# A change to a kernel

A Trainium2 kernel in raw Bass. Each change is traced through the code before it is run; then its result is given, and at the end why.

## The inputs

From the reference program:

~~~python
D_MODEL = 2048
BATCH = 1
SEQ = 256
DEPTH = 1
N_MEM = 256
BRANCH_W = 1024
N_BRANCH = 3
CHUNK = 128
SG_GROUPS = 8
SG_GROUP_W = BRANCH_W // SG_GROUPS
SSM_GROUP_W = 16
SSM_GROUPS = BRANCH_W // SSM_GROUP_W
SSM_STATE = 64
XA_HEADS = 4
XA_HEAD_DIM = BRANCH_W // XA_HEADS
N_IN = 7 * BRANCH_W + N_BRANCH * D_MODEL
EPS = 1e-6
DT_MIN = 1e-3
DT_MAX = 1e-1
EIG_CLIP = 1e-4
N_MIXERS = 2
GRID_W = 64
N_HEADS = 16
HEAD_DIM = D_MODEL // N_HEADS
WIN_H_MAX = 8
WIN_W = 16
CONV_WIDTH = 31
D_FF = 4 * D_MODEL
N_CONV_LAYERS = (DEPTH + N_MIXERS - 1) // N_MIXERS
N_NA_LAYERS = DEPTH // N_MIXERS
NORM_EPS = 1e-5
_drawn_inputs = setup_inputs
def setup_inputs(seed=0):
    out = dict(first_inputs(seed))
    for name, value in second_inputs(seed + 1).items():
        if name != "x":
            out[name + "_2"] = value
    return out
def setup_inputs(seed=0):
    import zlib
    import numpy as np
    out = dict(_drawn_inputs(seed))
    spreads = {}
    factors = {'mem_norm_g': 8.0,
     'sg_ln_g': 18.998,
     'sg_ln_b': 64.0,
     'ssm_a_re': 64.0,
     'ssm_a_im': 27.88,
     'ssm_log_dt': 28.112,
     'ssm_b_re': 38.296,
     'ssm_b_im': 38.296,
     'ssm_c_re': 37.992,
     'ssm_c_im': 38.536,
     'glu_w': 16.614,
     'glu_b': 64.0,
     'norm_mix_g_2': 6.061,
     'norm_ffn_g_2': 3.997,
     'final_norm_g_2': 7.809,
     'conv_b_pw1_2': 6.134,
     'conv_b_dw_2': 10.161,
     'conv_ln_g_2': 5.571,
     'conv_ln_b_2': 6.591,
     'conv_b_pw2_2': 4.078,
     'sg_b': 3.342}
    for name, (base, spread) in spreads.items():
        noise = np.random.default_rng([zlib.crc32(name.encode()), seed]).standard_normal(out[name].shape)
        drawn = base * np.exp(spread * noise) if base else spread * noise
        out[name] = __import__('jax').numpy.asarray(drawn.astype(out[name].dtype))
    for name, factor in factors.items():
        out[name] = (out[name] * factor).astype(out[name].dtype)
    return out
~~~

## The kernel

This version passes the check below. Parts that the changes do not touch are left out, as marked.

~~~python
import math
from contextlib import ExitStack
import numpy as np
import concourse.bass as bass
from concourse import mybir
F32 = mybir.dt.float32
F32R = mybir.dt.float32r
I32 = mybir.dt.int32
ALU = mybir.AluOpType
ACT = mybir.ActivationFunctionType
AX = mybir.AxisListType.X
T = 256
RAW, WN = 7, 4
# ... lines 14 to 17 left out
for _name, _w in (("pre", 16), ("memg", 16), ("post", 16), ("glub", 8), ("d", 8), ("mix", 16), ("ffn", 16),
                  ("fin", 16), ("bpw1", 32), ("bdw", 16), ("lng", 16), ("lnb", 16), ("bpw2", 16),
# ... lines 20 to 23 left out
class Job:
    def __init__(self, stage, t, kind, name, idx, nch):
        self.stage, self.t, self.kind, self.name, self.idx, self.nch = stage, t, kind, name, idx, nch
        self.banks, self.before, self.members = [], [], ()
        self.end = self.half = self.comb = self.evac = self.col = self.grp = 0
        self.tells = False
NEAR_S5 = ("au", "ag", "g0", "b0", "xg", "g2", "b2", "g1", "glu")
def plan():
    steps, jobs = [], []
    counts = {"half": 0, "comb": 0, "evac": 0, "grp": 0}
    held = [None] * 4
    b = 0
    def group(*members):
        nonlocal b
        for j in members:
            nb = 3 if j.stage in NEAR_S5 else 4
            for _ in range(2 if j.kind == "M" else 1):
                j.banks.append(b % nb)
                j.before.append(held[b % nb])
                held[b % nb] = j
                b = b % nb + 1
            if j.kind == "W":
                counts["comb"] += 1
                j.comb = counts["comb"]
# ... lines 48 to 54 stand in the diff
        for i in range(members[0].nch):
            for j in members:
                steps.append((j, i))
                j.end = len(steps)
    def together(stage, name, members, per, kpc):
# ... lines 60 to 63 left out
        for n, j in enumerate(members):
            if n % per == 0:
                bb = b % 4
                b = bb + 1
                j.before.append(held[bb])
            j.banks.append(bb)
            j.col = n % per * 256
            held[bb] = j
            if j.kind == "W":
                counts["comb"] += 1
                j.comb = counts["comb"]
            else:
                counts["evac"] += 1
                j.evac = counts["evac"]
# ... lines 78 to 141 left out
ON_PE = (4, 7, 10, 13, 14, 15)
ON_DVE = [t for t in range(16) if t not in ON_PE]
STEP, JOBS = plan()
NC = len(STEP)
# ... lines 146 to 149 left out
AT = {(j.stage, j.t): j for j in JOBS}
def end(stage, t):
    return AT[stage, t].end
def first(stage, t=0):
# ... lines 154 to 178 left out
    def wait_ge(self, sem, v):
        if self.seen.get(id(sem), 0) < v:
            self.e.wait_ge(sem, v)
            self.seen[id(sem)] = v
    def own(self):
        self.n += 1
        return 1
# ... lines 186 to 189 left out
def taps_plan():
# ... lines 191 to 213 left out
    for c in range(P1, end("gt", 15)):
        for j in ENDED.get(c, ()):
            if j.stage != "gt" or j.t not in ON_DVE:
                continue
            d = ON_DVE.index(j.t)
            while d >= 4 and d - 4 not in done:
                batch(("before", c))
            have = d + 1
        batch(c)
    while lanes or nxt < len(ON_DVE):
        batch("rest")
    return at
# ... lines 226 to 232 stand in the diff
HIGH_POST = range(POST + 3, POST + 11)
LN2 = P1_END
LAST_PAD = end("gt", 15)
HIGH_LN = range(LN2 + 4, LN2 + 10)
# ... lines 237 to 239 left out
def _build(nc, a, out, ctx):
    def sem(name):
        return ctx.enter_context(nc.semaphore(name))
# ... lines 243 to 247 left out
    o_raw, o_wh = 0, RAW * 4 * K1
    o_H = (RAW + WN) * 4 * K1
# ... lines 250 to 256 left out
    raw = at("raw", o_raw, RAW * CH).rearrange("p (s n) -> p s n", s=RAW)
    wl = at("wl", o_raw, RAW * CH, F32R).rearrange("p (s n) -> p s n", s=RAW)
# ... lines 259 to 266 left out
    Mf = tiles("Mf", o_M, 16)
# ... lines 268 to 304 left out
    F1 = tiles("F1", o_YB, 16)
    fold = [tiles(f"fold{i}", o_F + (8 + 4 * i) * K1, 4) for i in range(2)]
    wide = [at(f"wide{i}", o_F + i * 1152, 288) for i in range(6)]
    shifted = [at(f"shifted{i}", o_YA + i * 4 * 284 * 4, 4 * 284).rearrange("p (g x) -> p g x", g=4) for i in range(6)]
    xt = at("xt", o_M, 4096).rearrange("p (h n) -> p h n", h=2)
    finB = at("finB", o_YB, 2048)
    unseen = [at(f"unseen{h}", o_F + (20 + 2 * h) * K1, 512) for h in range(2)]
# ... lines 312 to 317 stand in the diff
    hp0 = HiLo(Yr[:, 0:32, :], 16)
    hp = HiLo(Hr, 16)
    mp = HiLo(Yr[:, 0:32, :], 16)
# ... lines 321 to 335 left out
    mA = keep[0]
    rows_sq = st[:, 18:26].rearrange("p (h g) -> p h g", h=2)
    rows_part, rows_r = st[:, 26:28], st[:, 28:30]
    def cv(name, i=0):
        off = C_OFF[name][0] + i
        return cst[:, off:off + 1]
# ... lines 342 to 351 left out
    s_raw = [sem(f"s_raw{i}") for i in range(RAW)]
# ... lines 353 to 356 left out
    s_v, s_a, s_p = sem("s_v"), sem("s_a"), sem("s_p")
    s_hi, s_low_v, s_low_g, s_mm = sem("s_hi"), sem("s_low_v"), sem("s_low_g"), sem("s_mm")
    s_half, s_comb, s_evac = sem("s_half"), sem("s_comb"), sem("s_evac")
# ... lines 360 to 380 left out
    s_psq, s_f0, s_fsq, s_xsq = sem("s_psq"), sem("s_f0"), sem("s_fsq"), sem("s_xsq")
    s_psum, s_fsum, s_xfp, s_xsum = sem("s_psum"), sem("s_fsum"), sem("s_xfp"), sem("s_xsum")
    s_mx, s_h1h, s_h1l = sem("s_mx"), sem("s_h1h"), sem("s_h1l")
    s_grp, s_unit, s_dg, s_wide, s_xf15 = sem("s_grp"), sem("s_unit"), sem("s_dg"), sem("s_wide"), sem("s_xf15")
    s_wdw, s_hb, s_pad, s_conv = sem("s_wdw"), sem("s_hb"), sem("s_pad"), sem("s_conv")
    s_zero, s_fold = sem("s_zero"), sem("s_fold")
    s_away = sem("s_away")
    s_shift = [sem(f"s_shift{i}") for i in range(3)]
    s_piv, s_mA, s_ctr, s_lsq, s_lnm = sem("s_piv"), sem("s_mA"), sem("s_ctr"), sem("s_lsq"), sem("s_lnm")
    s_lneps, s_lnroot, s_lns, s_lsil, s_cph, s_cpl = (sem("s_lneps"), sem("s_lnroot"), sem("s_lns"), sem("s_lsil"),
                                                      sem("s_cph"), sem("s_cpl"))
    s_h2h, s_h2l, s_fq, s_fqs = sem("s_h2h"), sem("s_h2l"), sem("s_fq"), sem("s_fqs")
    s_hm, s_hidh, s_hidl = sem("s_hm"), sem("s_hidh"), sem("s_hidl")
    s_first = sem("s_first")
    s_tx, s_xt, s_oq, s_fin, s_fin_a = sem("s_tx"), sem("s_xt"), sem("s_oq"), sem("s_fin"), sem("s_fin_a")
    def kept(j):
        return None if j.kind == "C" else {"au": scr[2 * j.t % 4], "ag": scr[(2 * j.t + 1) % 4], "g0": scr[j.t % 4], "xg": scr[j.t % 4],
                "g2": scr[j.t % 2], "b2": scr[2 + j.t % 2], "g1": Xf[:, j.t % 16, :], "glu": scr[j.t % 4],
                "bg": scr[j.t % 4], "b1": scr[j.t % 4], "bx": uT[:, j.t % 8, :], "q": qT[:, j.t % 8, :],
                "k": KT[:, j.t % 8, :], "b0": Mf[:, j.t % 16, :], "out": scrB[j.t % 2], "a": scrB[2 * j.t % 8],
                "gt": scrB[(2 * j.t + 1) % 8], "up": scrB[j.t % 8]}[j.stage]
    def done(w, j):
        if j.grp:
            w.wait_ge(s_grp, j.grp)
        else:
            w.wait_ge(s_mm, j.end)
    def of(j):
        return bank[j.banks[0]][:, j.col:j.col + T]
    def slot(t):
        return bank[4 + t % 2][:, 0:T]
    def conv_done(w, ts):
        w.wait_ge(s_conv, sum(t <= max(ts) for t in ON_DVE))
        for t in ON_PE:
            if t in ts:
                w.wait_ge(s_evac, AT["cv", t].evac)
    def sync(e):
        w = Waits(e)
# ... lines 418 to 430 stand in the diff
                    "(g c) x -> c g x", g=4)[:, :, r:r + 284]).then_inc(s_shift[i % 3], 16)
        e.dma_start(cst[:, 0:16], a["cst"][:, 0:16]).then_inc(s_cst0, 16)
        e.dma_start(Xf[:, 0:4, :], a["xT"][:, 0:4, :]).then_inc(s_x[0], 16)
        chunk(0)
        e.dma_start(Xf[:, 4:8, :], a["xT"][:, 4:8, :]).then_inc(s_x[1], 16)
        chunk(1)
        chunk(2)
        e.dma_start(Xf[:, 8:12, :], a["xT"][:, 8:12, :]).then_inc(s_x[2], 16)
        chunk(3)
        e.dma_start(Xf[:, 12:16, :], a["xT"][:, 12:16, :]).then_inc(s_x[3], 16)
        for c in range(4, RAW):
# ... lines 442 to 453 stand in the diff
            if j is not None and j.t in ON_PE and j.t < 14:
                shift(j.t)
            if c in (1, 3, 5, 7):
                i = c // 2
                e.dma_start(Mf[:, 4 * i:4 * i + 4, :], a["memT"][:, 4 * i:4 * i + 4, :]).then_inc(s_mem[i], 16)
# ... lines 459 to 480 left out
    def gpsimd(e):
        w = Waits(e)
        def low(c):
# ... lines 484 to 490 left out
            e.tensor_tensor(wl[:, c % RAW, :], raw[:, c % RAW, :], wh[:, c % WN, :].bitcast(F32),
                            ALU.subtract).then_inc(s_low_g, 1)
# ... lines 493 to 515 left out
        for c in range(1, NC):
# ... lines 517 to 525 left out
            if c == P1 + 10:
                w.wait_ge(s_mx, 16)
                for i in range(6):
                    e.memset(wide[i], 0.0).then_inc(s_zero, 1)
# ... lines 530 to 533 left out
    def scalar(e):
        w = Waits(e)
        def high(c):
            if c in PLAIN:
                return
            w.wait_ge(s_raw[c % RAW], 16 * (c // RAW + 1))
            if c >= WN:
                w.wait_ge(s_mm, c - WN + 1)
            e.activation(wh[:, c % WN, :], raw[:, c % RAW, :], ACT.Copy).then_inc(s_hi, 1)
# ... lines 543 to 545 left out
        def norm_across(n, dst):
            w.wait_ge(s_rb, n)
            e.activation(dst, bank[7][:, 0:T], ACT.Copy, scale=2048.0).then_inc(s_rstd, 1)
        def half(j, dst, **kw):
            w.wait_ge(s_mm, j.end)
            e.activation(dst, bank[j.banks[0]][:, T:2 * T], ACT.Copy, **kw).then_inc(s_half, 1)
        def gated(j, n, pair, **kw):
# ... lines 553 to 556 left out
            e.activation(pair.hi[:, j.t, :], s, ACT.Copy, **kw).then_inc(s_gh, 1)
        def evac(j):
# ... lines 559 to 564 left out
            elif j.stage == "av":
                w.wait_ge(s_mm, j.end)
                w.wait_ge(s_ml, 8)
                for i in range(2):
                    e.activation(vn[:, i, t * 512:t * 512 + 512], bank[j.banks[i]], ACT.Copy,
                                 accum_out=sums[:, i, t:t + 1]).then_inc(s_evac, 1)
# ... lines 571 to 573 left out
            elif j.stage == "v":
                w.wait_ge(s_mm, j.end)
                w.wait_ge(s_z, 4)
                for i in range(2):
                    e.activation(Vn[:, i, t * 512:t * 512 + 512], bank[j.banks[i]], ACT.Copy).then_inc(s_evac, 1)
# ... lines 579 to 582 left out
            elif j.stage == "ag":
# ... lines 584 to 586 left out
                w.wait_ge(s_mm, end("v", 1))
# ... lines 588 to 650 left out
            elif j.stage == "a":
                done(w, j)
                w.wait_ge(s_rstd, 4)
                if t >= 4:
                    w.wait_ge(s_pad, t - 3)
                e.activation(kept(j), of(j), ACT.Identity, bias=cv("bpw1", t)).then_inc(s_evac, 1)
            elif j.stage == "gt":
                done(w, j)
                w.wait_ge(s_hb, 1)
                if t >= 4:
                    w.wait_ge(s_pad, t - 3)
                e.activation(of(j) if t >= 14 else kept(j), of(j), ACT.Tanh, scale=0.5,
# ... lines 663 to 671 stand in the diff
                             bias=cv("bdw", t)).then_inc(s_evac, 1)
            elif j.stage == "p2":
                if t == 0:
                    e.preload_act_table(ACT.Sqrt)
                w.wait_ge(s_comb, j.comb)
                e.activation(h2.hi[:, t, :], Xf[:, t, :], ACT.Copy, scale=cv("ffn", t)).then_inc(s_h2h, 1)
# ... lines 678 to 680 left out
            elif j.stage == "up":
# ... lines 682 to 688 left out
                w.wait_ge(s_mm, FFN + 64 * q)
                e.activation(hid.hi[:, t % 16, :], kept(j), ACT.Copy).then_inc(s_hidh, 1)
            elif j.stage == "dn" and t >= 12:
                g = t - 12
                w.wait_ge(s_hidl, 64)
                for h in range(2):
                    w.wait_ge(s_evac, j.evac - 1 + h)
# ... lines 696 to 705 left out
        def softmax(c):
# ... lines 707 to 713 left out
            elif i < 10 and i % 5 == 4:
                w.wait_ge(s_tr, n + 1)
                w.wait_ge(s_mm, end("v", 1))
                e.activation(pT[:, :, s * 128:s * 128 + 128], bank[7][:, 256:512].rearrange("p (m t) -> p m t", m=2),
                             ACT.Copy).then_inc(s_pt, 1)
            elif i >= 10:
                n = 2 * h + i - 10
                w.wait_ge(s_pv, n + 1)
                e.activation(qT[:, n, :], bank[7][:, 0:T], ACT.Copy).then_inc(s_o, 1)
        def norm_v(c):
# ... lines 724 to 735 left out
            elif c in (LN_V + 4, LN_V + 5):
                i = c - LN_V - 4
                w.wait_ge(s_vrstd, 2)
                e.activation(vn[:, i, :], vn[:, i, :], ACT.Copy, scale=stat[:, 4 * i + 2:4 * i + 3]).then_inc(s_vn, 1)
        def gelu(c):
# ... lines 741 to 751 left out
            elif i == 4:
                w.wait_ge(s_gy, t + 1)
                w.wait_ge(s_mm, end("b0", 15))
                e.activation(gp.hi[:, t, :], uT[:, t, :], ACT.Copy, scale=0.5).then_inc(s_gph, 1)
        def out_first(t):
            j = AT["out", t]
# ... lines 758 to 761 left out
            e.activation(F0[:, t, :], kept(j), ACT.Copy, scale=cv("post", t)).then_inc(s_f0, 1)
# ... lines 763 to 767 left out
        def post(c):
            j = AT["out", 15]
# ... lines 770 to 773 left out
            e.activation(scrB[5], kept(j), ACT.Square, scale=cv("post", 15)).then_inc(s_fsq, 1)
            root(3, st[:, 0:2])
            e.activation(F0[:, 15, :], kept(j), ACT.Copy, scale=cv("post", 15)).then_inc(s_f0, 1)
            root(4, st[:, 4:6])
            e.preload_act_table(ACT.Tanh)
            for t in range(16):
                w.wait_ge(s_mx, t + 1)
                w.wait_ge(s_mm, c)
# ... lines 782 to 793 stand in the diff
            e.preload_act_table(ACT.Silu)
            high(LN2 + 3)
            for n, (t0, nt) in enumerate(NORMED):
# ... lines 797 to 800 left out
                for t in range(t0, t0 + nt):
                    e.activation(val[:, t - t0, :], Mf[:, t, :], ACT.Silu, scale=cv("lng", t),
                                 bias=cv("lnb", t)).then_inc(s_lsil, 1)
                w.wait_ge(s_lsil, t0 + nt)
                e.activation(cp.hi[:, t0:t0 + nt, :], val, ACT.Copy).then_inc(s_cph, 1)
                if n >= 3:
                    high(LN2 + 1 + n)
        e.preload_act_table(ACT.Sqrt)
        for i in range(4):
            for t in range(4 * i, 4 * i + 4):
                w.wait_ge(s_cst0, 16)
                w.wait_ge(s_x[i], 16)
                e.activation(hp0.hi[:, t, :], Xf[:, t, :], ACT.Copy, scale=cv("pre", t)).then_inc(s_x0h, 1)
            for c in ((0,), (1, 2), (3, 4), ())[i]:
                high(c)
        for c in range(1, NC + 1):
# ... lines 817 to 819 left out
            if c in (end("gt", 1), LAST_PAD):
# ... lines 821 to 832 left out
            if c - 1 in X_N[0:8]:
                u = 2 * X_N.index(c - 1)
                w.wait_ge(s_xn, u // 2 + 1)
                e.activation(hp.hi[:, u:u + 2, :], Xf[:, u:u + 2, :], ACT.Copy).then_inc(s_hh, 1)
            if MEM_SQ <= c < MEM_SQ + 4:
# ... lines 838 to 840 left out
                e.activation(sq0[:, 4 * i:4 * i + 4, :], Mf[:, 4 * i:4 * i + 4, :], ACT.Square).then_inc(s_xq, 1)
# ... lines 842 to 845 left out
            if MEM_N + 1 <= c < MEM_N + 9:
                u = 2 * (c - MEM_N - 1)
                w.wait_ge(s_mn, u // 2 + 1)
                w.wait_ge(s_mm, end("q", 7))
                e.activation(mp.hi[:, u:u + 2, :], Mf[:, u:u + 2, :], ACT.Copy).then_inc(s_mh, 1)
# ... lines 851 to 864 left out
            if j is not None:
                t = j.t
                w.wait_ge(s_mg, 32 + t + 1)
                w.wait_ge(s_mm, end("glu", 7))
                e.activation(mgp.hi[:, t, :], Mf[:, t, :], ACT.Copy, scale=0.5).then_inc(s_mgh, 1)
# ... lines 870 to 880 left out
                post(c)
            if c in (PIVOT + 2, NEXT + 1):
                conv_squares(0 if c == PIVOT + 2 else 1)
# ... lines 884 to 891 stand in the diff
                root(5, keep[1])
            if FFN + 6 < c <= FFN + 22 and (c - FFN) % 2 == 1:
                n = (c - FFN - 7) // 2
                w.wait_ge(s_tx, n + 1)
                e.activation(xt[:, n % 2, n // 2 * 512:n // 2 * 512 + 512], bank[4 + n % 3], ACT.Copy).then_inc(s_xt, 1)
        w.wait_ge(s_fin_a, 2)
        e.dma_start(out[:, 1, 0:1024], xt[:, 1, 0:1024]).then_inc(s_out, 16)
    def vector(e):
        w = Waits(e)
        def low(c):
# ... lines 902 to 904 left out
            e.tensor_tensor(wl[:, c % RAW, :], raw[:, c % RAW, :], wh[:, c % WN, :].bitcast(F32),
                            ALU.subtract).then_inc(s_low_v, 1)
# ... lines 907 to 930 left out
        def scaled(i, buf, gname, r, s_scaled, s_high, pair, s_low):
# ... lines 932 to 935 left out
            if i >= 2:
                u = 2 * i - 4
                w.wait_ge(s_high, i - 1)
                e.tensor_tensor(pair.lo[:, u:u + 2, :], buf[:, u:u + 2, :], pair.hi[:, u:u + 2, :].bitcast(F32),
                                ALU.subtract).then_inc(s_low, 1)
        def add_half(j, dst):
            w.wait_ge(s_half, j.half)
            e.tensor_tensor(dst, dst, bank[j.banks[0]][:, 0:T], ALU.add).then_inc(s_comb, 1)
# ... lines 944 to 947 left out
        def gated(j, n, other, pair, scale=None):
# ... lines 949 to 953 left out
            if scale is None:
                e.tensor_tensor(pair.lo[:, j.t, :], s, pair.hi[:, j.t, :].bitcast(F32), ALU.subtract).then_inc(s_gl, 1)
            else:
                e.scalar_tensor_tensor(pair.lo[:, j.t, :], s, scale, pair.hi[:, j.t, :].bitcast(F32), ALU.mult,
                                       ALU.subtract).then_inc(s_gl, 1)
        def evac(j):
# ... lines 960 to 988 left out
            elif j.stage in ("b2", "b1"):
# ... lines 990 to 997 left out
                e.tensor_tensor(Mf[:, t, :], Mf[:, t, :], kept(j), ALU.add).then_inc(s_mg, 1)
# ... lines 999 to 1003 left out
            elif j.stage == "glu":
                add_half(j, kept(j))
                w.wait_ge(s_comb, j.comb)
                e.tensor_scalar(kept(j), kept(j), cv("glub", t), 0.5, ALU.add, ALU.mult).then_inc(s_glb, 1)
# ... lines 1008 to 1016 left out
            elif j.stage == "gt":
                if t == 0:
                    e.tensor_scalar(hb, cvs("bpw1")[:, 16:32], 0.5, None, ALU.mult).then_inc(s_hb, 1)
                taps(("before", j.end))
                if t < 15:
                    w.wait_ge(s_evac, j.evac)
                if t in ON_PE:
                    w.wait_ge(s_zero, ON_PE.index(t) + 1)
                    pad = wide[ON_PE.index(t)]
                else:
                    d = ON_DVE.index(t)
# ... lines 1028 to 1032 left out
                if t == 15:
                    taps("rest")
                    centre(2)
                    centre(3)
                    w.wait_ge(s_ctr, 3)
                    w.wait_ge(s_fold, 1)
                    e.tensor_tensor(fold[0], fold[0], Mf[:, 8:12, :], ALU.add).then_inc(s_fold, 1)
# ... lines 1040 to 1046 stand in the diff
                    e.tensor_tensor(fold[1], fold[1], F1[:, 8:12, :], ALU.add).then_inc(s_fold, 1)
                    w.wait_ge(s_fold, 7)
                    w.wait_ge(s_lsq, 4)
                    fold_to_one(1, F1, 7)
                    low(j.end + 3)
            elif j.stage == "p2":
                done(w, j)
                e.scalar_tensor_tensor(Xf[:, t, :], bk[:, 0:T], cv("bpw2", t), Xf[:, t, :], ALU.add,
# ... lines 1055 to 1059 left out
                e.scalar_tensor_tensor(h2.lo[:, t, :], Xf[:, t, :], cv("ffn", t), h2.hi[:, t, :].bitcast(F32), ALU.mult,
                                       ALU.subtract).then_inc(s_h2l, 1)
                w.wait_ge(s_fq, t + 1)
                if t == 0:
                    e.tensor_scalar(keep[0], scrB[0], 1.0, None, ALU.mult).then_inc(s_fqs, 1)
                else:
                    w.wait_ge(s_fqs, t)
                    e.tensor_tensor(keep[0], keep[0], scrB[t % 8], ALU.add).then_inc(s_fqs, 1)
            elif j.stage == "up":
# ... lines 1069 to 1072 left out
                e.tensor_tensor(s, s, keep[1], ALU.mult).then_inc(s_v, w.own())
# ... lines 1074 to 1077 left out
                e.tensor_tensor(hid.lo[:, t % 16, :], s, hid.hi[:, t % 16, :].bitcast(F32),
                                ALU.subtract).then_inc(s_hidl, 1)
            elif j.stage == "dn":
# ... lines 1081 to 1085 left out
                w.wait_ge(s_mm, j.end)
                w.wait_ge(s_xt, 8)
                for h in range(2):
                    x = xt[:, h, g * 512:g * 512 + 512]
                    e.tensor_tensor(x, x, bank[j.banks[h]], ALU.add).then_inc(s_evac, 1)
# ... lines 1091 to 1100 left out
        def last_half(j, h):
            if h == 0:
                w.wait_ge(s_first, 1)
            else:
                w.wait_ge(s_mm, j.end)
            x, row_r = xt[:, h, 1536:2048], rows_r[:, h:h + 1]
            e.tensor_tensor(x, x, bank[j.banks[h]], ALU.add).then_inc(s_evac, 1)
# ... lines 1108 to 1133 left out
        def vexp(dst, x, t1, t2):
# ... lines 1135 to 1150 left out
            for i, c in enumerate((1 / 720, 1 / 120, 1 / 24, 1 / 6, 0.5, 1.0)):
                w.wait_ge(s_v, w.n)
                e.scalar_tensor_tensor(dst, dst, c, x, ALU.add, ALU.mult).then_inc(s_v, w.own())
                if i == 0:
                    e.tensor_tensor(t1, t1, t2, ALU.subtract).then_inc(s_v, w.own())
# ... lines 1156 to 1197 left out
        def s5_scales():
# ... lines 1199 to 1216 left out
            e.tensor_tensor(V(15), V(15), V(0), ALU.subtract).then_inc(s_v, w.own())
# ... lines 1218 to 1234 left out
            e.tensor_tensor(Cs[:, 0, :, :], Cs[:, 0, :, :], ct[:, 1, :, :], ALU.subtract).then_inc(s_v, w.own())
# ... lines 1236 to 1238 left out
            e.scalar_tensor_tensor(Cs[:, 1, :, :], Cs[:, 1, :, :], -1.0, ct[:, 0, :, :], ALU.mult,
                                   ALU.subtract).then_inc(s_s5, 1)
        def s5_main(c):
# ... lines 1242 to 1254 left out
            elif i == 2:
                w.wait_ge(s_m, n + 1)
                e.tensor_tensor(wm1[:, 0, :], wm1[:, 0, :], wm2[:, 1, :], ALU.add).then_inc(s_v, w.own())
                e.tensor_tensor(wm1[:, 1, :], wm1[:, 1, :], wm2[:, 0, :], ALU.subtract).then_inc(s_v, w.own())
# ... lines 1259 to 1264 left out
            elif i == 4:
# ... lines 1266 to 1270 left out
                else:
                    w.wait_ge(s_mm, end("v", 1))
# ... lines 1273 to 1275 left out
        def s5_out(t):
# ... lines 1277 to 1280 left out
            e.tensor_tensor(uT[:, t, :], uT[:, t, :], bank[6][:, T:2 * T], ALU.subtract).then_inc(s_s5y, 1)
        def gelu(c):
# ... lines 1283 to 1293 left out
            elif i == 4:
                w.wait_ge(s_gph, t + 1)
                w.wait_ge(s_gy, t + 1)
                e.scalar_tensor_tensor(gp.lo[:, t, :], y, 0.5, gp.hi[:, t, :].bitcast(F32), ALU.mult,
                                       ALU.subtract).then_inc(s_gpl, 1)
        def norm_v(c):
            if c == LN_V:
                w.wait_ge(s_evac, AT["av", 1].evac)
# ... lines 1302 to 1355 left out
        def out_first(t):
            w.wait_ge(s_psq, t + 1)
            if t == 0:
                e.tensor_scalar(keep[0], scrB[2], 1.0, None, ALU.mult).then_inc(s_psum, 1)
            else:
                w.wait_ge(s_psum, t)
                e.tensor_tensor(keep[0], keep[0], scrB[2 + t % 2], ALU.add).then_inc(s_psum, 1)
        def out_second(t):
# ... lines 1364 to 1369 left out
            if t == 0:
                e.tensor_scalar(keep[2], scrB[6], 1.0, None, ALU.mult).then_inc(s_xfp, 1)
            else:
                e.tensor_tensor(keep[2], keep[2], scrB[6], ALU.add).then_inc(s_xfp, 1)
# ... lines 1374 to 1382 left out
        def post(c):
# ... lines 1384 to 1422 left out
            for t in range(16):
                w.wait_ge(s_wide, 2)
                if t >= 2:
                    w.wait_ge(s_h1l, t - 1)
                w.wait_ge(s_v, w.n)
                e.scalar_tensor_tensor(slot(t), Xf[:, t, :], cv("mix", t), bank[7][:, T:2 * T], ALU.mult,
                                       ALU.mult).then_inc(s_mx, 1)
# ... lines 1430 to 1432 left out
                w.wait_ge(s_mx, t + 1)
                w.wait_ge(s_h1h, t + 1)
                e.tensor_tensor(h1.lo[:, t, :], slot(t), h1.hi[:, t, :].bitcast(F32),
                                ALU.subtract).then_inc(s_h1l, 1)
# ... lines 1437 to 1439 left out
        def taps(c):
            for lane, d, j in TAPS.get(c, ()):
# ... lines 1442 to 1444 left out
                if j == 0:
                    w.wait_ge(s_wdw, 1)
                    w.wait_ge(s_pad, t + 1)
                    if d >= 2:
                        w.wait_ge(s_conv, d - 1)
                    e.tensor_scalar(ac, pad[:, 0:T], wj, cv("bdw", t), ALU.mult, ALU.add).then_inc(s_v, w.own())
                    lane_at[lane] = w.n
                else:
                    w.wait_ge(s_v, lane_at[lane])
                    if j < 30:
                        e.scalar_tensor_tensor(ac, pad[:, j:j + T], wj, ac, ALU.mult, ALU.add).then_inc(s_v, w.own())
                        lane_at[lane] = w.n
                    else:
# ... lines 1458 to 1463 stand in the diff
            w.wait_ge(s_fold, n + 1)
            e.tensor_tensor(f[:, 0, :], f[:, 0, :], f[:, 1, :], ALU.add).then_inc(s_fold, 1)
            w.wait_ge(s_fold, n + 2)
            w.wait_ge(s_ctr, 4)
            e.tensor_tensor(f[:, 0, :], f[:, 0, :], src[:, 12, :], ALU.add).then_inc(s_fold, 1)
        def centre(n):
# ... lines 1470 to 1483 stand in the diff
            e.tensor_tensor(mm, m, m, ALU.mult).then_inc(s_v, w.own())
            w.wait_ge(s_v, w.n)
            e.scalar_tensor_tensor(rs, sq, 1e-5, mm, ALU.add, ALU.subtract).then_inc(s_lneps, 1)
# ... lines 1487 to 1492 left out
            across(mr, 2, s_dg)
            low(LN2 + 2)
            def times(n):
# ... lines 1496 to 1503 stand in the diff
                t0, nt = NORMED[n]
                w.wait_ge(s_cph, n + 1)
                e.tensor_tensor(cp.lo[:, t0:t0 + nt, :],
                                bank[4 + n % 2][:, 0:nt * T].rearrange("p (n t) -> p n t", n=nt),
                                cp.hi[:, t0:t0 + nt, :].bitcast(F32), ALU.subtract).then_inc(s_cpl, 1)
            times(0)
            for n, (t0, nt) in enumerate(NORMED):
                f = Mf[:, t0:t0 + nt, :]
                w.wait_ge(s_v, w.n)
                w.wait_ge(s_wide, 4)
                e.tensor_tensor(f, f, row(bank[7][:, T:2 * T]).broadcast_to((128, nt, T)),
                                ALU.subtract).then_inc(s_lns, 1)
# ... lines 1516 to 1521 left out
        for i in range(4):
            for t in range(4 * i, 4 * i + 4):
                w.wait_ge(s_x0h, t + 1)
                e.scalar_tensor_tensor(hp0.lo[:, t, :], Xf[:, t, :], cv("pre", t), hp0.hi[:, t, :].bitcast(F32),
                                       ALU.mult, ALU.subtract).then_inc(s_x0l, 1)
# ... lines 1527 to 1530 left out
        for c in range(1, NC + 1):
# ... lines 1532 to 1577 left out
            if j is not None:
# ... lines 1579 to 1581 left out
                e.scalar_tensor_tensor(mgp.lo[:, t, :], Mf[:, t, :], 0.5, mgp.hi[:, t, :].bitcast(F32), ALU.mult,
                                       ALU.subtract).then_inc(s_mgl, 1)
# ... lines 1584 to 1595 left out
            if c == POST:
                post(c)
                e.tensor_scalar(cvs("wdw"), cvs("wdw"), 0.5, None, ALU.mult).then_inc(s_wdw, 1)
            if P1 <= c <= P1_END:
# ... lines 1600 to 1617 stand in the diff
                rstd(5, keep[1], 1e-5)
    def tensor(e):
        w = Waits(e)
        ACTS = {"bx": (hp0, s_x0l, 1, 0), "q": (hp0, s_x0l, 1, 0), "av": (hp, s_hl, 2, 0), "k": (mp, s_ml, 2, 0),
# ... lines 1622 to 1624 left out
                "out": (mgp, s_mgl, 1, 0), "p1g": (h1, s_h1l, 1, 0), "a": (h1, s_h1l, 1, 0), "gt": (h1, s_h1l, 1, 0), "p2g": (cp, s_cpl, 0, 0),
# ... lines 1626 to 1634 left out
        def chunk(c):
            j, i = STEP[c]
            pair, s_act, per, n0 = ACTS.get(j.stage, (None,) * 4)
            n0 = j.t // 4 * 16 if j.stage == "dn" else n0
            if i == 0:
# ... lines 1640 to 1647 stand in the diff
            s, r = c % WN, c % RAW
            first_part, last_part = i == 0, i == j.nch - 1
            if j.kind != "W":
                low_there(c)
            if j.kind == "G":
                ins = chunk_for_all(j, i, s, r, pair, s_act, per)
            elif j.kind == "M":
                for kk in range(2):
# ... lines 1656 to 1659 left out
                    for h in range(2):
                        xh = pair.hi[:, k, h * 128:h * 128 + 128]
                        xl = pair.lo[:, k, h * 128:h * 128 + 128]
                        dst = bank[j.banks[h]]
# ... lines 1664 to 1666 left out
            elif j.kind == "W":
                dst = bank[j.banks[0]]
# ... lines 1669 to 1689 left out
            ins.then_inc(s_mm, 1)
        def last_chunks():
            j, (pair, s_act, per, n0) = STEP[NC - 1][0], ACTS["dn"]
            for h in range(2):
                for c in range(NC - 4, NC):
                    s, r, i = c % WN, c % RAW, STEP[c][1]
                    low_there(c)
                    for kk in range(2):
# ... lines 1698 to 1703 left out
                        dst = bank[j.banks[h]]
                        e.matmul(dst, xh, rh, start=False, stop=False)
                        e.matmul(dst, xh, rl, start=False, stop=False)
                        ins = e.matmul(dst, xl, rh, start=False, stop=c == NC - 1 and kk == 1)
                    if h == 1:
                        ins.then_inc(s_mm, 1)
                if h == 0:
                    ins.then_inc(s_first, 1)
        def chunk_for_all(lead, i, s, r, pair, s_act, per):
            n = len(lead.members)
            for kk in range(lead.kpc):
                k = lead.kpc * i + kk
                w.wait_ge(s_act, ready(per, k))
                for m, j in enumerate(lead.members):
                    if k == 0:
# ... lines 1719 to 1726 stand in the diff
                    if j.kind == "W":
                        both = bank[j.banks[0]]
                        e.matmul(both.rearrange("p (h t) -> p h t", h=2), lh, pair.both[:, :, k, :], start=a, stop=z,
                                 skip_group_check=True)
# ... lines 1731 to 1758 left out
        def bu(tt):
            w.wait_ge(s_u, tt + 1)
            w.wait_ge(s_bc, 64)
            w.wait_ge(s_evac, AT["v", 1].evac)
# ... lines 1763 to 1781 left out
        def softmax(c):
            h, i = divmod(c - ATT, 12)
            n, s = 2 * h + i // 5, i // 5
            if i < 10 and i % 5 == 0:
                w.wait_ge(s_comb, AT["k", 7].comb)
# ... lines 1787 to 1801 left out
            elif i >= 10:
                n = 2 * h + i - 10
                w.wait_ge(s_evac, AT["v", 1].evac)
# ... lines 1805 to 1810 left out
        def taps(c, j):
            w.wait_ge(s_raw[c % RAW], 16 * (c // RAW + 1))
            w.wait_ge(s_shift[j.idx % 3], 64 * (j.idx // 3 + 1))
            for m in range(8):
                for g in range(4):
                    n = 32 * (8 * g + m)
                    ins = e.matmul(bank[j.banks[0]][32 * g:32 * g + 32, 0:T], raw[:, c % RAW, n:n + 32],
                                   shifted[j.idx][:, g, 4 * m:4 * m + T], start=m == 0, stop=m == 7)
            ins.then_inc(s_mm, 1)
# ... lines 1820 to 1824 left out
        def sums_conv():
            w.wait_ge(s_mA, 1)
            w.wait_ge(s_fold, 6)
            stats(fold[0][:, 0, :], 0, first_part=True)
            w.wait_ge(s_fold, 10)
            stats(fold[1][:, 0, :], 2)
        def norm_conv():
            w.wait_ge(s_fold, 11)
# ... lines 1833 to 1841 stand in the diff
            w.wait_ge(s_dg, 4)
            e.matmul(bank[7][:, T:2 * T], unit, dg[:, 2:4, :], start=True, stop=True).then_inc(s_wide, 1)
        for c in range(NC):
# ... lines 1845 to 1899 left out
            if c == PIVOT:
                conv_done(w, range(4))
                w.wait_ge(s_eps, 4)
                sum_of(7, Mf, range(4), first_part=True, last_part=True).then_inc(s_piv, 1)
# ... lines 1904 to 1910 left out
            if FFN + 6 <= c < FFN + 22 and (c - FFN) % 2 == 0:
                n = (c - FFN - 6) // 2
                w.wait_ge(s_comb, AT["p2", 15].comb)
# ... lines 1914 to 1940 left out
def kernel(**x):
# ... lines 1942 to 2005 left out
    aps = {k: nc.dram_tensor(f"in_{k}", v.shape, mybir.dt.from_np(v.dtype), kind="ExternalInput").ap()
           for k, v in arrays.items()}
    aps["padded"] = nc.dram_tensor("padded", (6, 128, 288), F32).ap()
# ... lines 2009 to 2013 left out
~~~

## The check

Each version is built for the chip and then run in the instruction-level simulator with its race detector on. The run must end, and the outputs must be finite and agree with the reference within bounds. A version can fail by a data race, a semaphore race, a deadlock, NaN or inf, wrong values, a read of memory that it has not written, or a refusal by the build. The simulator fills memory that was never written with NaN and refuses most reads of bytes that still belong to an earlier tile.

## Change 1, to the kernel above

~~~diff
--- before.py
+++ after.py
@@ -48,7 +48,7 @@
                 if j.stage not in ("p2", "dn"):
                     counts["half"] += 1
                     j.half = counts["half"]
-            else:
+            elif j.kind != "C" or j.t < 13:
                 counts["evac"] += len(j.banks)
                 j.evac = counts["evac"]
             jobs.append(j)
@@ -226,7 +226,7 @@
 TAPS = taps_plan()
 PIVOT, NEXT = end("gt", 8) + 2, end("gt", 12) + 2
 OUT, FFN = first("out"), first("up")
-CENTRED = ((0, 4), (4, 4), (8, 4), (12, 1), (13, 2), (15, 1))
+CENTRED = ((0, 4), (4, 4), (8, 4), (12, 1), (13, 1), (14, 1), (15, 1))
 NORMED = ((0, 1), (1, 1)) + tuple((t, 2) for t in range(2, 16, 2))
 NORMED_FOR = [next(n + 1 for n, (t, nt) in enumerate(NORMED) if t <= k < t + nt) for k in range(16)]
 POST = end("out", 15)
@@ -312,6 +312,7 @@
     extra = [at(f"extra{i}", o_F + (33 + i) * K1, T) for i in range(2)]
     keep = [at(f"keep{i}", o_F + 16 * K1 + i * K1, T) for i in range(4)]
     scrB = [at(f"scrB{i}", o_F + 20 * K1 + i * K1, T) for i in range(8)]
+    pivot = keep[1:4]
     dg = at("dg", o_F + 35 * K1, 512).rearrange("p (n t) -> p n t", n=4)
     unit = at("unit", o_F + 37 * K1, 128)
     bank = [ctx.enter_context(nc.psum_tensor(f"bank{i}", [128, 512], F32))[:, :] for i in range(8)]
@@ -418,13 +419,10 @@
         def chunk(c):
             j, i = STEP[c]
             e.dma_start(raw[:, c % RAW, :], a[j.name][j.idx, i, :, :]).then_inc(s_raw[c % RAW], 16)
-        def shift(t, between=()):
+        def shift(t):
             i = ON_PE.index(t)
             w.wait_ge(s_pad, t + 1)
             e.dma_start(a["padded"][i, :, :], wide[i]).then_inc(s_away, 16)
-            for c in between:
-                w.wait_ge(s_mm, c - RAW + 1)
-                chunk(c)
             w.wait_ge(s_away, 16 * (i + 1))
             for r in range(4):
                 e.dma_start(shifted[i][32 * r:32 * r + 32, :, :], a["padded"][i, :, :].rearrange(
@@ -442,12 +440,7 @@
             chunk(c)
         e.dma_start(cst[:, 16:NCONST], a["cst"][:, 16:NCONST]).then_inc(s_cst, 16)
         for c in range(1, NC + 1):
-            if c == LAST_PAD - 2:
-                shift(14)
-            if c == LAST_PAD:
-                shift(15, between=(LN2 + 1,))
-                chunk(LN2 + 2)
-            if c + RAW - 1 < NC and c not in (LAST_PAD - 2, LAST_PAD - 1):
+            if c + RAW - 1 < NC:
                 w.wait_ge(s_mm, c)
                 chunk(c + RAW - 1)
             j = ended(c - 2, "gt")
@@ -663,9 +656,14 @@
                              bias=hb[:, t:t + 1]).then_inc(s_evac, 1)
                 if t == 15:
                     e.preload_act_table(ACT.Sqrt)
+                    w.wait_ge(s_pad, 16)
+                    for g in range(4):
+                        o = 32 * g
+                        e.activation(shifted[5][o:o + 32, g, :], wide[5][o:o + 32, g:g + 284],
+                                     ACT.Copy).then_inc(s_shift[2], 4)
                     conv_squares(2)
                     conv_squares(3)
-            elif j.stage == "cv":
+            elif j.stage == "cv" and t < 13:
                 w.wait_ge(s_mm, j.end)
                 w.wait_ge(s_h1l, 16)
                 e.activation(Mf[:, t, :], bank[j.banks[0]][:, 0:T], ACT.Identity, scale=0.5,
@@ -782,12 +780,21 @@
                 e.activation(h1.hi[:, t, :], slot(t), ACT.Copy).then_inc(s_h1h, 1)
                 if t % 2 == 1:
                     high(c + 3 + t // 2)
+        def shift_away(t):
+            w.wait_ge(s_pad, t + 1)
+            e.dma_start(a["padded"][ON_PE.index(t), :, :], wide[ON_PE.index(t)]).then_inc(s_away, 16)
+        def shift_back(t):
+            i = ON_PE.index(t)
+            w.wait_ge(s_away, 16 * (i + 1))
+            for r in range(4):
+                e.dma_start(shifted[i][32 * r:32 * r + 32, :, :], a["padded"][i, :, :].rearrange(
+                    "(g c) x -> c g x", g=4)[:, :, r:r + 284]).then_inc(s_shift[i % 3], 16)
         def conv_squares(n):
             t0, nt = CENTRED[n]
             w.wait_ge(s_ctr, n + 1)
             e.activation(F1[:, t0:t0 + nt, :], Mf[:, t0:t0 + nt, :], ACT.Square).then_inc(s_lsq, 1)
         def norm_conv():
-            conv_squares(5)
+            conv_squares(6)
             high(LN2 + 2)
             w.wait_ge(s_lneps, 1)
             e.activation(st[:, 10:12], st[:, 10:12], ACT.Sqrt).then_inc(s_lnroot, 1)
@@ -884,8 +891,12 @@
             if c == PIVOT:
                 w.wait_ge(s_piv, 1)
                 e.activation(mA, bank[7][:, 0:T], ACT.Copy, scale=4.0).then_inc(s_mA, 1)
-            if c == LN2 - 1:
-                conv_squares(4)
+            if c == end("gt", 14) + 1:
+                shift_away(14)
+            if c == end("gt", 14) + 2:
+                shift_back(14)
+            if c in (LN2 - 2, LN2 - 1):
+                conv_squares(4 if c == LN2 - 2 else 5)
             if c == LN2:
                 norm_conv()
             if c == FFN + 3:
@@ -1040,7 +1051,16 @@
                     w.wait_ge(s_evac, j.evac)
                 e.scalar_tensor_tensor(pad[:, 15:271], of(j) if t >= 14 else kept(j), 1.0, kept(AT["a", t]), ALU.add,
                                        ALU.mult).then_inc(s_pad, 1)
+                if t == 14:
+                    fold_early()
                 if t == 15:
+                    w.wait_ge(s_pad, 16)
+                    for r in range(4):
+                        for g in range(4):
+                            if g != r:
+                                e.tensor_scalar(shifted[5][32 * r:32 * r + 32, g, :],
+                                                wide[5][32 * g:32 * g + 32, r:r + 284], 1.0, None,
+                                                ALU.mult).then_inc(s_shift[2], 4)
                     w.wait_ge(s_fold, 3)
                     fold_to_one(0, Mf, 3)
                     w.wait_ge(s_lsq, 3)
@@ -1458,6 +1478,12 @@
                         w.wait_ge(s_h1l, t + 1)
                         e.scalar_tensor_tensor(Mf[:, t, :], pad[:, j:j + T], wj, ac, ALU.mult,
                                                ALU.add).then_inc(s_conv, 1)
+        def fold_early():
+            w.wait_ge(s_ctr, 2)
+            w.wait_ge(s_mx, 16)
+            e.tensor_tensor(fold[0], Mf[:, 0:4, :], Mf[:, 4:8, :], ALU.add).then_inc(s_fold, 1)
+            w.wait_ge(s_lsq, 2)
+            e.tensor_tensor(fold[1], F1[:, 0:4, :], F1[:, 4:8, :], ALU.add).then_inc(s_fold, 1)
         def fold_to_one(i, src, n):
             f = fold[i]
             e.tensor_tensor(f[:, 0:2, :], f[:, 0:2, :], f[:, 2:4, :], ALU.add).then_inc(s_fold, 1)
@@ -1470,14 +1496,22 @@
             t0, nt = CENTRED[n]
             m = Mf[:, t0:t0 + nt, :]
             w.wait_ge(s_mA, 1)
+            if t0 >= 13:
+                j = AT["cv", t0]
+                w.wait_ge(s_mm, j.end)
+                w.wait_ge(s_h1l, 16)
+                w.wait_ge(s_v, w.n)
+                e.scalar_tensor_tensor(Mf[:, t0, :], bank[j.banks[0]][:, 0:T], 0.5, pivot[t0 - 13], ALU.mult,
+                                       ALU.subtract).then_inc(s_ctr, 1)
+                return
             conv_done(w, range(t0, t0 + nt))
             e.tensor_tensor(m, m, row(mA).broadcast_to((128, nt, T)), ALU.subtract).then_inc(s_ctr, 1)
         def norm_conv():
             m, sq = st[:, 14:16], st[:, 16:18]
             mm, rs, mr = st[:, 8:10], st[:, 10:12], st[:, 12:14]
-            w.wait_ge(s_lsq, 5)
+            w.wait_ge(s_lsq, 6)
             e.tensor_tensor(fold[1][:, 1, :], F1[:, 13, :], F1[:, 14, :], ALU.add).then_inc(s_fold, 1)
-            centre(5)
+            centre(6)
             w.wait_ge(s_lnm, 1)
             e.tensor_scalar(st[:, 14:18], bank[7][:, 0:4], 1.0, None, ALU.mult).then_inc(s_v, w.own())
             w.wait_ge(s_v, w.n)
@@ -1496,8 +1530,8 @@
                 t0, nt = NORMED[n]
                 f = Mf[:, t0:t0 + nt, :]
                 w.wait_ge(s_wide, 3)
-                w.wait_ge(s_ctr, 6)
-                w.wait_ge(s_lsq, 6)
+                w.wait_ge(s_ctr, 7)
+                w.wait_ge(s_lsq, 7)
                 e.tensor_tensor(f, f, row(bank[6][:, 0:T]).broadcast_to((128, nt, T)),
                                 ALU.mult).then_inc(s_v, w.own())
             def low_part(n):
@@ -1600,18 +1634,16 @@
                 taps(c)
             if c in (PIVOT + 1, NEXT):
                 centre(0 if c == PIVOT + 1 else 1)
+            if c == NEXT:
+                for t in (13, 14, 15):
+                    e.tensor_scalar(pivot[t - 13], mA, cv("bdw", t), None, ALU.subtract).then_inc(s_v, w.own())
+            if c == LN2 - 2:
+                centre(4)
             if c == LN2 - 1:
-                centre(4)
-                w.wait_ge(s_ctr, 5)
+                centre(5)
+                w.wait_ge(s_ctr, 6)
                 w.wait_ge(s_fold, 6)
                 e.tensor_tensor(fold[0][:, 1, :], Mf[:, 13, :], Mf[:, 14, :], ALU.add).then_inc(s_fold, 1)
-            if c == NEXT + 2:
-                w.wait_ge(s_ctr, 2)
-                w.wait_ge(s_mx, 16)
-                e.tensor_tensor(fold[0], Mf[:, 0:4, :], Mf[:, 4:8, :], ALU.add).then_inc(s_fold, 1)
-            if c == NEXT + 3:
-                w.wait_ge(s_lsq, 2)
-                e.tensor_tensor(fold[1], F1[:, 0:4, :], F1[:, 4:8, :], ALU.add).then_inc(s_fold, 1)
             if c == LN2:
                 norm_conv()
             if c == FFN + 3:
@@ -1640,8 +1672,10 @@
                 for before in j.before:
                     if before is not None and before.kind == "W":
                         w.wait_ge(s_comb, before.comb)
+                    elif before is not None and before.evac:
+                        w.wait_ge(s_evac, before.evac)
                     elif before is not None:
-                        w.wait_ge(s_evac, before.evac)
+                        w.wait_ge(s_ctr, before.t - 8)
             if j.kind == "C":
                 taps(c, j)
                 return
@@ -1719,8 +1753,10 @@
                         for before in j.before:
                             if before is not None and before.kind == "W":
                                 w.wait_ge(s_comb, before.comb)
+                            elif before is not None and before.evac:
+                                w.wait_ge(s_evac, before.evac)
                             elif before is not None:
-                                w.wait_ge(s_evac, before.evac)
+                                w.wait_ge(s_ctr, before.t - 8)
                     o = (kk * n + m) * 128
                     lh, ll = wh[:, s, o:o + 128], wl[:, r, o:o + 128]
                     a, z = k == 0 and j.col == 0, k == 15
@@ -1833,9 +1869,9 @@
             stats(fold[0][:, 1, :], 0)
             w.wait_ge(s_fold, 12)
             stats(fold[1][:, 1, :], 2)
-            w.wait_ge(s_ctr, 6)
+            w.wait_ge(s_ctr, 7)
             stats(Mf[:, 15, :], 0)
-            w.wait_ge(s_lsq, 6)
+            w.wait_ge(s_lsq, 7)
             stats(F1[:, 15, :], 2).then_inc(s_lnm, 1)
             w.wait_ge(s_dg, 3)
             e.matmul(bank[6][:, 0:T], unit, dg[:, 0:2, :], start=True, stop=True).then_inc(s_wide, 1)
~~~

### Trace

1. The diff in order.
 - `plan`: kind "C" jobs with t >= 13 no longer count in `evac`; their `j.evac` stays 0.
 - `CENTRED`: (13,2) splits into (13,1) and (14,1), so there are seven entries.
 - `pivot = keep[1:4]`: a new name on old bytes.
 - `sync`: `shift` loses `between`; the calls for t = 14 and 15 and the two skipped chunk loads go.
 - ACT, gt 15: four copies `wide[5]` -> `shifted[5]`, each adding 4 to `s_shift[2]`; "cv" evacuation only for t < 13.
 - ACT: `shift_away(14)` and `shift_back(14)` issue DMAs that add to `s_away` and `s_shift[1]`; `conv_squares` is renumbered.
 - DVE: twelve copies into `shifted[5]`, `fold_early` after gt 14, `centre` from PSUM for t >= 13, pivots at NEXT, new counts for `s_lsq` and `s_ctr`.
 - PE: bank reuse waits `s_ctr >= before.t - 8` where `evac` is 0; `stats` waits of 7.

2. Uncounted evacuations. Could a wait for cv 13..15 become empty? `conv_done` would use evac 0, but `centre` returns before it when `t0 >= 13`. Bank reuse on PE takes `s_ctr` 5, 6, 7 for t = 13, 14, 15. Entries 0..3 of `CENTRED` give 4 increments, and entries 4, 5, 6 give the 5th, 6th and 7th, each fired by the DVE read of that bank. The counts agree.

3. Arithmetic of `centre`. Pivot is `mA - bdw`; the result is `0.5*psum - (mA - bdw) = 0.5*psum + bdw - mA`. The earlier form was scale 0.5 with bias `bdw`, then minus `mA`: equal. `centre(1)`, just before, waits `s_mA`, and the reader waits `s_v, w.n`. `keep[1]` is next written at FFN + 3 by `rstd(5, keep[1], 1e-5)`. Printed earlier use of `keep[2]` ends with the post norm. One input is PSUM and one SBUF, which VectorE may take. The accumulators of the tap lanes are on left-out lines.

4. The copies into `shifted[5]`. The DMA form puts row `32g+c`, columns `r:r+284`, at partition `32r+c`, group g. ACT writes g = r: partitions o..o+31 from the same partitions, columns g.. . DVE writes the twelve with g != r: partitions 32r from 32g, columns r.. . For r = 0, g = 1: partitions 0..31 from 32..63, columns 0..283. For r = 3, g = 2: 96..127 from 64..95, columns 3..286 of 288. All are in bounds, disjoint, with quadrant starts and one SBUF tensor input. Both engines wait `s_pad` 16. The sum is 4*4 + 12*4 = 64, so idx 5 reaches 128 in `s_shift[2]` over idx 2's 64, the PE's wait `64 * (5 // 3 + 1) = 128`. The full total is needed, so no partial mix can satisfy it.

5. Could ACT block at gt 15? Its tanh, which increments `s_evac`, is issued before the wait for `s_pad` 16; DVE needs that tanh, the taps and cv 10, all earlier on ACT. No cycle appears. `fold_early` waits `s_lsq` 2 from ACT at `NEXT + 1 = end(gt,12) + 3`, an earlier place on ACT if a tile takes about four steps; the planning lines are left out.

6. Fold counts. `fold_early` gives 1 and 2; the add of `Mf[8:12]` 3; `fold_to_one(0)` 4, 5, 6; the add of `F1[8:12]` 7; `fold_to_one(1)` 8, 9, 10; LN2 - 1 gives 11; `norm_conv` 12. PE waits 6, 10, 11, 12. `s_lsq` 6 is the square of t = 14 and 7 that of t = 15. All fit.

7. Now `s_away`, which two queues share after the change. Sync, for t = 13 (i = 3), issues `e.dma_start(a["padded"][i, :, :], wide[i]).then_inc(s_away, 16)` and then `w.wait_ge(s_away, 16 * (i + 1))`, that is 64. Before this, 48 had come from i = 0..2, each awaited by sync before the next. ACT, for t = 14, waits only `s_pad` 15 and issues its own DMA with `s_away` + 16. Previously `shift(14)` sat on sync behind the wait for 64. Does anything still hold ACT's DMA back until sync has passed 64?

8. `s_pad` 15 comes from DVE at gt 14, which needs the PE's gt 14 and ACT's tanh; `shifted[3]` is read by cv 13 only. The possible link is weight chunks: sync loads chunk `c + 6`, then runs `shift(13)` at `c = e13 + 2`, where e13 = end(gt,13). Chunks up to index e13 + 8 are thus issued before the wait for 64; e13 + 9 is the first after it. PE needs chunks below e14 for gt 14.

9. How far apart are e13 and e14? `o_wh = RAW * 4 * K1` over seven slots means about 1024 floats a chunk if K1 is 1 KiB, so a 2048 by 128 tile takes two chunks, and a pair a, gt four steps. Then e14 = e13 + 4, perhaps 5 with a cv step. The removed skip shows chunks LAST_PAD + 4 and + 5 equal LN2 + 1 and LN2 + 2, so LN2 = LAST_PAD + 3 and the three last cv steps follow gt 15.

10. Could ACT's own weight conversion supply the order? With WN = 4, at c = e14 + 1 it can have run at most about `high(e14 + 4)`. With four steps that is index LAST_PAD = e13 + 8, the cv 13 chunk; `taps` reads raw weights and non-"W" chunks such as these take no high part if in `PLAIN` (its definition is left out). Even without that, e13 + 8 is loaded before the wait for 64. With a cv step between tiles 13 and 14, e13 + 9 is cv 13's own chunk, again plain. So no printed line closes the link.

11. Result for the wait of 64: 48 plus part of sync's DMA plus part of ACT's DMA can make 64 while the padded rows of i = 3 have not all landed. The Trainium skill's DMA page warns of exactly this for two DMAs in flight sharing a semaphore: engines finish independently and early completions fill the count. ACT's wait for 80 needs all five and is sound. The sync wait is not.

12. `s_shift[1]` is shared by idx 1 and 4, but cv 7 is awaited on PE well before gt 14, as far as the printed order shows. Bank handling and values otherwise hold.

13. Weighing: values, counts and bounds close; the fault is that the wait `s_away >= 64` on sync can be met by ACT's increment for tile 14. The order depends on step spacing that is partly left out, but every plausible spacing leaves it open. The forecast is a semaphore race.

Verdict before the run: it fails with a semaphore race (chance of passing: 24 in 100).

### Result

The version failed with a semaphore race.

~~~text
SemaphoreRace: Activation (I-4107) increments semaphore 222:s_away from 64 to 80 and is not ordered after SP (I-979)'s wait for it >= 64, which can be met by SP (I-977) (incremented it to 64) and also by this update: on hardware the wait may pass after either.
~~~

## Why change 1 failed

Another version passed the same check. Against the failing version:

~~~diff
--- before.py
+++ after.py
@@ -385,7 +385,7 @@
     s_grp, s_unit, s_dg, s_wide, s_xf15 = sem("s_grp"), sem("s_unit"), sem("s_dg"), sem("s_wide"), sem("s_xf15")
     s_wdw, s_hb, s_pad, s_conv = sem("s_wdw"), sem("s_hb"), sem("s_pad"), sem("s_conv")
     s_zero, s_fold = sem("s_zero"), sem("s_fold")
-    s_away = sem("s_away")
+    s_away, s_away14 = sem("s_away"), sem("s_away14")
     s_shift = [sem(f"s_shift{i}") for i in range(3)]
     s_piv, s_mA, s_ctr, s_lsq, s_lnm = sem("s_piv"), sem("s_mA"), sem("s_ctr"), sem("s_lsq"), sem("s_lnm")
     s_lneps, s_lnroot, s_lns, s_lsil, s_cph, s_cpl = (sem("s_lneps"), sem("s_lnroot"), sem("s_lns"), sem("s_lsil"),
@@ -782,10 +782,10 @@
                     high(c + 3 + t // 2)
         def shift_away(t):
             w.wait_ge(s_pad, t + 1)
-            e.dma_start(a["padded"][ON_PE.index(t), :, :], wide[ON_PE.index(t)]).then_inc(s_away, 16)
+            e.dma_start(a["padded"][ON_PE.index(t), :, :], wide[ON_PE.index(t)]).then_inc(s_away14, 16)
         def shift_back(t):
             i = ON_PE.index(t)
-            w.wait_ge(s_away, 16 * (i + 1))
+            w.wait_ge(s_away14, 16)
             for r in range(4):
                 e.dma_start(shifted[i][32 * r:32 * r + 32, :, :], a["padded"][i, :, :].rearrange(
                     "(g c) x -> c g x", g=4)[:, :, r:r + 284]).then_inc(s_shift[i % 3], 16)
~~~

The rule that decides the case comes from the message and from the DMA skill page: a semaphore wait is sound only if no increment beyond those it means to count can help meet it.

`shift` on sync issues the DMA of `wide[i]` with `then_inc(s_away, 16)` and waits `s_away >= 16 * (i + 1)`. For tile 13, `i` is 3. Tiles 4, 7 and 10 leave 48, so tile 13's DMA brings 64: that is I-977, and the wait is I-979. `shift_away(14)` issues its DMA from ACT on the same semaphore, after only `s_pad` 15. Nothing printed puts it after I-979. The message reports it as I-4107, 64 to 80.

In the passing kernel every `s_away` DMA was issued by sync, and each was awaited before the next.

The repair's `s_away14` takes ACT's increment away, and `shift_back` waits 16 on it. Only sync then adds to `s_away`. This cures the race.

A chip can be harmed. The DMA page says that early engine completions of a second DMA on one semaphore can fill the count, and reports stale data from that. Sync would then read `padded[3]` too early for tile 13's convolution. How often, not run.

The trace in hindsight. Steps 7 to 11 decided it: they put ACT's increment beside sync's wait for 64 and looked for an order between them. The recounts hold: 48 after three shifts, 64 and 80 after the next two, chunk e13 + 8 issued before the wait, LN2 = LAST_PAD + 3, sixteen increments of 4, a sum of 64, for `shifted[5]`, twelve on `s_fold`. Step 5 errs in one clause: the taps that it places "earlier on ACT" are issued by `taps` in `vector`, on DVE itself, earlier in its own order, so the finding of no cycle stands. Steps 9 and 10 rested on left-out planning lines, `K1` and `PLAIN`; the message settles their doubt, since the checker found no order. Step 5's fold and square order, step 3's `keep` bytes and step 12's `s_shift[1]` stay as assumed in the passing version, which leaves those lines unchanged, so the check found no fault in them.

To carry over. When a DMA that increments a shared semaphore moves to another engine's queue, check every wait on that semaphore: where a wait does not mean to count the new increment, which could still help meet it, that increment must be ordered after the wait, or after the increments which that wait counts, or have its own semaphore.
